# A change to a kernel

A Trainium2 kernel in Tile. Each change is traced through the code before it is run; then its result is given, and at the end why.

## The inputs

From the reference program:

~~~python
D_MODEL = 1024
BATCH = 1
SEQ = 256
DEPTH = 4
GRID_W = 64
CTX_LEN = 256
N_MIXERS = 3
D_FF = 4 * D_MODEL
EPS = 1e-6
GLA_HEADS = 4
GLA_KEY_DIM = D_MODEL // 2
GLA_VAL_DIM = D_MODEL
GLA_DK = GLA_KEY_DIM // GLA_HEADS
GLA_DV = GLA_VAL_DIM // GLA_HEADS
GLA_RANK = 16
GLA_TAU = 16.0
GLA_CHUNK = 64
CONV_WIDTH = 31
CONV_PAD = CONV_WIDTH // 2
ATTN_HEAD_DIM = 64
ATTN_Q_HEADS = D_MODEL // ATTN_HEAD_DIM
ATTN_KV_HEADS = 4
ATTN_GROUP = ATTN_Q_HEADS // ATTN_KV_HEADS
ATTN_Q_DIM = ATTN_Q_HEADS * ATTN_HEAD_DIM
ATTN_KV_DIM = ATTN_KV_HEADS * ATTN_HEAD_DIM
ATTN_BLOCK = 128
ATTN_SCALE = ATTN_HEAD_DIM ** -0.5
ROPE_THETA = 10000.0
N_GLA = (DEPTH + 2) // 3
N_CONV = (DEPTH + 1) // 3
N_ATTN = DEPTH // 3
kernel_name = "hybrid_gla_conformer_gqa_dit_trunk"
_drawn_inputs = setup_inputs
def setup_inputs(seed: int = 0) -> dict:
    key = jax.random.key(seed)
    ks = iter(jax.random.split(key, 40))
    D = D_MODEL
    def nrm(shape, scale):
        return jax.random.normal(next(ks), shape, jnp.float32) * scale
    return {
        "x": nrm((BATCH, SEQ, D), 1.0),
        "c": nrm((BATCH, D), 1.0),
        "ctx": nrm((BATCH, CTX_LEN, D), 1.0),
        "c_ctx": nrm((D,), 1.0),
        "w_mod": nrm((DEPTH, D, 6 * D), 0.5 * D ** -0.5),
        "b_mod": nrm((DEPTH, 6 * D), 0.01),
        "g_norm_mix": 1.0 + nrm((DEPTH, D), 0.02),
        "g_norm_mlp": 1.0 + nrm((DEPTH, D), 0.02),
        "w_mlp_in": nrm((DEPTH, D, D_FF), D ** -0.5),
        "w_mlp_out": nrm((DEPTH, D_FF, D), D_FF ** -0.5),
        "gla_w_in": nrm((N_GLA, D, 2 * GLA_KEY_DIM + 2 * GLA_VAL_DIM), D ** -0.5),
        "gla_w_g1": nrm((N_GLA, 2, D, GLA_RANK), D ** -0.5),
        "gla_w_g2": nrm((N_GLA, 2, GLA_RANK, GLA_KEY_DIM), GLA_RANK ** -0.5),
        "gla_b_g": nrm((N_GLA, 2, GLA_KEY_DIM), 0.1),
        "gla_g_head": 1.0 + nrm((N_GLA, GLA_DV), 0.02),
        "gla_w_out": nrm((N_GLA, GLA_VAL_DIM, D), GLA_VAL_DIM ** -0.5),
        "conv_w_pw1": nrm((N_CONV, D, 2 * D), D ** -0.5),
        "conv_b_pw1": nrm((N_CONV, 2 * D), 0.01),
        "conv_w_dw": nrm((N_CONV, CONV_WIDTH, D), CONV_WIDTH ** -0.5),
        "conv_b_dw": nrm((N_CONV, D), 0.01),
        "conv_ln_g": 1.0 + nrm((N_CONV, D), 0.02),
        "conv_ln_b": nrm((N_CONV, D), 0.01),
        "conv_w_pw2": nrm((N_CONV, D, D), D ** -0.5),
        "conv_b_pw2": nrm((N_CONV, D), 0.01),
        "attn_w_qkv": nrm((N_ATTN, D, ATTN_Q_DIM + 2 * ATTN_KV_DIM), D ** -0.5),
        "attn_g_q": 1.0 + nrm((N_ATTN, ATTN_HEAD_DIM), 0.02),
        "attn_g_k": 1.0 + nrm((N_ATTN, ATTN_HEAD_DIM), 0.02),
        "attn_w_out": nrm((N_ATTN, ATTN_Q_DIM, D), ATTN_Q_DIM ** -0.5),
    }
def setup_inputs(seed=0):
    import zlib
    import numpy as np
    out = dict(_drawn_inputs(seed))
    spreads = {}
    factors = {'g_norm_mix': 5.015,
     'g_norm_mlp': 3.285,
     'gla_b_g': 4.385,
     'gla_g_head': 8.0,
     'conv_b_pw1': 48.187,
     'conv_b_dw': 40.055,
     'conv_ln_g': 52.841,
     'conv_ln_b': 200.0,
     'conv_b_pw2': 64.0,
     'attn_g_q': 27.93,
     'attn_g_k': 31.069}
    for name, (base, spread) in spreads.items():
        noise = np.random.default_rng([zlib.crc32(name.encode()), seed]).standard_normal(out[name].shape)
        drawn = base * np.exp(spread * noise) if base else spread * noise
        out[name] = __import__('jax').numpy.asarray(drawn.astype(out[name].dtype))
    for name, factor in factors.items():
        out[name] = (out[name] * factor).astype(out[name].dtype)
    return out
~~~

## The kernel

This version passes the check below. Parts that the changes do not touch are left out, as marked.

~~~python
from contextlib import ExitStack
import concourse.bass as bass
import concourse.tile as tile
from concourse import mybir
from concourse._compat import with_exitstack
F32 = mybir.dt.float32
FR = mybir.dt.float32r
U8 = mybir.dt.uint8
ACTF = mybir.ActivationFunctionType
ALU = mybir.AluOpType
AX = mybir.AxisListType
P = 128
D = 1024
KD = 8
T = 512
N_CTX = 256
EPS = 1e-6
CH = 64
TAPS = 31
PAD = 15
HEAD_SCALE = 128.0 ** -0.5
ATT_SCALE = 0.125
TAU = 16.0
EXP_LN = "natural_log_exp_and_others"
C_GMIX, C_GMLP, C_BMOD = 0, 32, 64
C_BG = C_BMOD + 192
C_GH = C_BG + 16
C_BPW1 = C_GH + 4
C_BDW = C_BPW1 + 16
C_LNG = C_BDW + 8
C_LNB = C_LNG + 8
# ... lines 32 to 38 stand in the diff
    nc = tc.nc
    cst = ctx.enter_context(tc.tile_pool(name="cst", bufs=1))
    wp = ctx.enter_context(tc.tile_pool(name="wp", bufs=1))
    ap_ = ctx.enter_context(tc.tile_pool(name="acts", bufs=1))
    sm = ctx.enter_context(tc.tile_pool(name="small", bufs=1))
    pp = ctx.enter_context(tc.tile_pool(name="pp", bufs=1, space=bass.MemoryType.PSUM))
    act = nc.scalar.activation
    stt = nc.vector.scalar_tensor_tensor
# ... lines 47 to 58 stand in the diff
    par = cst.tile([P, N_PAR], F32, name="par")
    ident = cst.tile([P, P], F32, name="ident")
# ... lines 61 to 73 stand in the diff
    nc.sync.dma_start(out=cs, in_=io["cs"])
    nc.sync.dma_start(out=par, in_=io["par"])
    nc.sync.dma_start(out=ident, in_=io["ident"])
    def load_x():
        for k in range(KD):
            nc.sync.dma_start(out=x[:, k], in_=io["xt"][k])
# ... lines 80 to 113 stand in the diff
        hi = alloc(name="hi", dt=FR)
        act(out=hi[:, cols], in_=src, func=ACTF.Copy)
        lo = alloc(name="lo", dt=FR)
        tt(out=lo[:, cols], in0=src, in1=hi.bitcast(F32)[:, cols], op=ALU.subtract)
        return hi, lo
    def htile(name="h", dt=F32):
        return ap_.tile([P, T], dt, tag="h", name=name, bufs=16)
    def mm3(o, w, wsl, a, cols, first, last):
        wh, wl = w
        ah, al = a
        mm(out=o, lhsT=wh[:, wsl], rhs=ah[:, cols], start=first, stop=False)
        mm(out=o, lhsT=wh[:, wsl], rhs=al[:, cols], start=False, stop=False)
        mm(out=o, lhsT=wl[:, wsl], rhs=ah[:, cols], start=False, stop=last)
    def project(srcs, acts, cols, done, first=3):
        n = 0
        while n < len(srcs):
            many = first if n == 0 else 1
# ... lines 131 to 144 stand in the diff
                tok = slice(t * P, t * P + P)
                for i in range(2):
                    k = 2 * kk + i
                    ah, al = acts[k]
                    ws = slice(i * T, i * T + T)
# ... lines 150 to 167 stand in the diff
        for j in range(4):
            o = 16 * b + 4 * j
# ... lines 170 to 186 stand in the diff
        r = sm.tile([P, 64], F32, tag="rs_r", name="rs_r", bufs=3)[:, 0:n]
        act(out=r, in_=v, func=ACTF.Ln)
        act(out=r, in_=r, func=ACTF.Exp, scale=-0.5)
        a = sm.tile([P, 64], F32, tag="rs_a", name="rs_a", bufs=2)[:, 0:n]
        tt(out=a, in0=r, in1=r, op=ALU.mult)
# ... lines 192 to 205 stand in the diff
                   start=q == 0, stop=q == len(srcs) - 1)
        return ps
    def norm(gain, shift, streams=(0, 1)):
        lo_c, hi_c = streams[0] * N_CTX, streams[-1] * N_CTX + N_CTX
        cols = slice(lo_c, hi_c)
        acc = st("acc")
        for k in range(KD):
            if k == 0:
                act(out=acc[:, cols], in_=x[:, k, cols], func=ACTF.Square)
            else:
                sq = tmp("sq")
                act(out=sq[:, cols], in_=x[:, k, cols], func=ACTF.Square)
                tt(out=acc[:, cols], in0=acc[:, cols], in1=sq[:, cols], op=ALU.add)
        blocks = range(lo_c // P, hi_c // P)
        s = sums([acc], blocks)
        rs = spread(rsqrt(s[:, 0:len(blocks)], len(blocks), 1.0 / D), blocks)
        h = []
        for k in range(KD):
            u = tmp("u")
            hi, lo = htile("hhi", FR), htile("hlo", FR)
# ... lines 226 to 240 left out
    def mlp(i, streams=(0, 1)):
        cols = slice(streams[0] * N_CTX, streams[-1] * N_CTX + N_CTX)
# ... lines 243 to 254 left out
        def g_out(g):
            project([io["w_mlp_out"][i, 8 * g + m] for m in range(8)], [s_of[g, k] for k in range(8)],
                    cols, lambda m, p: residual(m, p, gate, streams), first=1)
        g_in(0)
        for g in range(1, 4):
            g_in(g)
            g_out(g - 1)
        g_out(3)
    def gla(i, j, last):
        h = norm(amix[i], modt[i][:, 0:8])
        qs = slice(N_CTX, T) if last else slice(0, T)
        q0 = qs.start
        oblk = (2, 3) if last else (0, 1, 2, 3)
# ... lines 268 to 281 stand in the diff
        z1 = hd("z1s")
        act(out=z1, in_=zp, func=ACTF.Copy)
        v = {}
        def v_group(cg):
            def done(ps):
                for t in range(4):
                    v[t, cg] = st("v")
# ... lines 289 to 299 stand in the diff
                m = tmp("gm")
                ts(out=m, in0=ps, scalar1=bg, scalar2=0.0, op0=ALU.add, op1=ALU.min)
                act(out=a, in_=a, func=ACTF.Exp, scale=-1.0)
                act(out=a, in_=a, func=ACTF.Ln, bias=1.0)
                tt(out=m, in0=m, in1=a, op=ALU.subtract)
                b = st("lg")
                rev = slice(None) if d == 0 else slice(None, None, -1)
                nc.vector.tensor_tensor_scan(out=b[:, rev], data0=mask, data1=m[:, rev], initial=0.0,
                                             op0=ALU.mult, op1=ALU.add)
                lg[d, hh] = b
        qk = {}
        def qk_head(hh):
            def dq(m, p):
                qk["q", hh] = p
            def dk(m, p):
                qk["k", hh] = p
            project([io["gla_q"][j, hh]], h, qs, dq, first=1)
            project([io["gla_k"][j, hh]], h, full, dk, first=1)
        rt = {}
        def r_tiles(ms):
            def done(n, p):
                rt[ms[n]] = st("r")
                act(out=rt[ms[n]][:, qs], in_=p[:, qs], func=ACTF.Silu)
# ... lines 323 to 329 stand in the diff
                b = lg[d, hh]
                e = hd("e")
                act(out=e, in_=b, func=ACTF.Exp, scale=1.0 / TAU)
                act(out=b, in_=b, func=ACTF.Exp, scale=-1.0 / TAU)
                ev = e.rearrange("p (c t) -> p c t", t=CH)
                el = ev[:, :, CH - 1:CH] if d == 0 else ev[:, :, 0:1]
                eb = sm.tile([P, 8, 1], F32, tag="eb", name="eb", bufs=4)
                nc.vector.tensor_copy(out=eb, in_=el)
                dec = sm.tile([P, 4], F32, tag="dec", name="dec", bufs=4)
                tt(out=dec, in0=eb[:, 0::2, 0], in1=eb[:, 1::2, 0], op=ALU.mult)
                qb = hd("qb")
                stt(out=qb[:, qs], in0=qp_[:, qs], scalar=HEAD_SCALE, in1=e[:, qs], op0=ALU.mult, op1=ALU.mult)
# ... lines 342 to 344 left out
                tt(out=kd.rearrange("p (c t) -> p c t", t=CH), in0=kb.rearrange("p (c t) -> p c t", t=CH),
                   in1=eb.to_broadcast([P, 8, CH]), op=ALU.mult)
                c1, c2 = (0, 1) if d == 0 else (1, 0)
                def half(tl, c, lo=0):
                    return tl.rearrange("p (b c t) -> p b c t", c=2, t=CH)[:, lo:, c]
                qx = e
                o0 = q0 // P
                ebv = eb.rearrange("p (b c) o -> p b c o", c=2)
                act(out=half(qx, c1, o0), in_=half(qb, c1, o0), func=ACTF.Copy)
                tt(out=half(qx, c2, o0), in0=half(qb, c2, o0),
                   in1=ebv[:, o0:, c1].to_broadcast([P, 4 - o0, CH]), op=ALU.mult)
                kx = b
# ... lines 357 to 363 stand in the diff
                act(out=kt[:, 0:3 * P], in_=pt[:, 0:3 * P], func=ACTF.Copy)
# ... lines 365 to 371 stand in the diff
                    if prev is None:
                        nc.vector.tensor_copy(out=s, in_=ps[:, 0:256])
                    else:
                        stt(out=s, in0=prev, scalar=dec[:, bl:bl + 1], in1=ps[:, 0:256],
                            op0=ALU.mult, op1=ALU.add)
# ... lines 377 to 385 stand in the diff
                for w, o0 in ((lo_, 0), (hi_, CH)):
                    mm(out=a_ps[o0:o0 + CH, o0:o0 + CH], lhsT=kf[:, w], rhs=qf[:, w], start=True, stop=True)
                    mm(out=a_ps[o0:o0 + CH, P:P + CH], lhsT=kr[:, w], rhs=qr[:, w], start=True, stop=True)
                mm(out=a_ps[0:CH, CH:P], lhsT=kdf[:, lo_], rhs=qf[:, hi_], start=True, stop=True)
                mm(out=a_ps[CH:P, 0:CH], lhsT=kdr[:, hi_], rhs=qr[:, lo_], start=True, stop=True)
                a = ap_.tile([P, P], F32, tag="a", name="a", bufs=2)
                tt(out=a, in0=a_ps[:, 0:P], in1=twice, op=ALU.mult)
                for o0 in (0, CH):
                    w = slice(o0, o0 + CH)
                    nc.vector.copy_predicated(out=a[w, w], mask=upper[w], data=a_ps[w, P:P + CH])
                for eh in range(2):
                    o = op[eh][:, t0:t0 + P]
                    sl = slice(P * eh, P * eh + P)
                    hs = sf.get(bl), sr.get(bl)
                    seq = [(v[bl, hh // 2][:, 256 * (hh % 2) + P * eh:256 * (hh % 2) + P * eh + P], a)]
                    if hs[0] is not None:
                        seq.append((hs[0][:, sl], qxf[:, t0:t0 + P]))
                    if hs[1] is not None:
# ... lines 404 to 416 stand in the diff
                y = tmp("y")
# ... lines 418 to 436 stand in the diff
        h = norm(amix[i], modt[i][:, 0:8])
        full = slice(0, T)
        cv = {}
        def glu(c):
            got = {}
            def done(n, p):
                if n == 0:
                    got["a"] = p
                else:
                    sg = tmp("sg")
                    act(out=sg, in_=p, func=ACTF.Sigmoid, bias=par[:, C_BPW1 + 8 + c:C_BPW1 + 9 + c])
                    u = st("u")
                    stt(out=u, in0=got["a"], scalar=par[:, C_BPW1 + c:C_BPW1 + c + 1], in1=sg,
                        op0=ALU.add, op1=ALU.mult)
                    got["u"] = u
            project([io["conv_pw1"][c], io["conv_pw1"][8 + c]], h, full, done, first=2)
            return got["u"]
        taps = [PAD] + [w for w in range(TAPS) if w != PAD]
        def spans(w):
            s = w - PAD
# ... lines 457 to 498 stand in the diff
            act(out=sq, in_=cv[c], func=ACTF.Square)
            us[c] = sq
            for b in range(4):
                mm(out=sps[:, b:b + 1], lhsT=cv[c][:, b * P:b * P + P], rhs=ones,
                   start=n == 0 and b == 0, stop=n == 7 and b == 3)
            if n == 0:
                sq_acc = st("sq_acc")
                nc.vector.tensor_copy(out=sq_acc, in_=sq)
            else:
                tt(out=sq_acc, in0=sq_acc, in1=sq, op=ALU.add)
        s2 = sums([sq_acc], range(4))
        mean = sm.tile([P, 4], F32, tag="ln_m", name="ln_m")
        ts(out=mean, in0=sps[:, 0:4], scalar1=1.0 / D, scalar2=None, op0=ALU.mult)
        var = sm.tile([P, 4], F32, tag="ln_v", name="ln_v")
        tt(out=var, in0=mean, in1=mean, op=ALU.mult)
        stt(out=var, in0=s2[:, 0:4], scalar=1.0 / D, in1=var, op0=ALU.mult, op1=ALU.subtract)
# ... lines 515 to 521 stand in the diff
            tt(out=cv[c], in0=cv[c], in1=ms, op=ALU.subtract)
            act(out=cv[c], in_=cv[c], func=ACTF.Silu, scale=par[:, C_LNG + c:C_LNG + c + 1],
                bias=par[:, C_LNB + c:C_LNB + c + 1])
            y.append(split(cv[c], htile))
        nc.scalar.preload_act_table_set(EXP_LN)
        def done(m, p):
            t = tmp("pw2")
            act(out=t, in_=p, func=ACTF.Identity, bias=par[:, C_BPW2 + m:C_BPW2 + m + 1])
            residual(m, t, modt[i][:, 16:24], (0, 1))
# ... lines 531 to 536 stand in the diff
        def heads(ps, a, n, t, r):
            q = tmp("qh")[:, 0:n * 64]
            q3 = q.rearrange("p (h e) -> p h e", e=64)
            tt(out=q3, in0=ps.rearrange("p (h e) -> p h e", e=64), in1=r.unsqueeze(2).to_broadcast([P, n, 64]),
               op=ALU.mult)
            if t < 2:
                tt(out=q3, in0=q3, in1=gqk[:, a].unsqueeze(1).to_broadcast([P, n, 64]), op=ALU.mult)
                return q
            w = tmp("qw")[:, 0:n * 64]
            w3 = w.rearrange("p (h e) -> p h e", e=64)
            for hf in range(2):
# ... lines 548 to 550 left out
            tt(out=q3, in0=q3, in1=ropeg[:, 0, a, t - 2].unsqueeze(1).to_broadcast([P, n, 64]), op=ALU.mult)
            tt(out=q, in0=q, in1=w, op=ALU.add)
            return q
        def rstd(ps, n, col0):
            ss = sm.tile([P, 32], F32, tag="ss", name="ss", bufs=2)[:, 0:4 * n]
            for t in range(4):
                sq = tmp("qsq")[:, 0:n * 64]
                act(out=sq, in_=ps[t][:, col0:col0 + n * 64], func=ACTF.Square)
                nc.vector.tensor_reduce(out=ss[:, t * n:t * n + n], in_=sq.rearrange("p (h e) -> p h e", e=64),
                                        axis=AX.X, op=ALU.add)
            return rsqrt(ss, 4 * n, 1.0 / 64)
        def done_kv(ps):
            r = rstd(ps, 4, 0)
            for t in range(4):
                vt[t] = ap_.tile([P, 256], F32, tag="state", name="vt", bufs=7)
                act(out=vt[t], in_=ps[t][:, 256:512], func=ACTF.Copy)
                kn = heads(ps[t][:, 0:256], 1, 4, t, r[:, t * 4:t * 4 + 4])
                kn2 = tmp("kn2")
# ... lines 569 to 575 stand in the diff
                    act(out=kt[c][:, t * P:t * P + P], in_=tp[:, c * P:c * P + P], func=ACTF.Copy)
        def done_q(cg):
            def done(ps):
# ... lines 579 to 585 stand in the diff
                        act(out=qt[4 * cg + c][:, t * P:t * P + P], in_=tp[:, c * P:c * P + P], func=ACTF.Copy)
            return done
# ... lines 588 to 657 stand in the diff
    import numpy as np
    f = {k: np.asarray(v) for k, v in inputs.items()}
    assert all(v.dtype == np.float32 for v in f.values())
    def units(w):
        k, m = w.shape
        return w.reshape(k // 1024, 8, P, m // P, P).transpose(0, 3, 2, 1, 4).reshape(-1, P, 1024)
    def units_tm(w):
        return w.reshape(4, 2, P, -1, T).transpose(3, 0, 2, 1, 4).reshape(-1, 4, P, 1024)
    def cols(v):
        return v.reshape(-1, P).T
# ... lines 668 to 670 left out
    cs = np.zeros((P, KD, 32), np.float32)
# ... lines 672 to 674 left out
    taps = f["conv_w_dw"][0].reshape(TAPS, KD, P).transpose(2, 1, 0).reshape(P, KD * TAPS)
# ... lines 676 to 706 left out
def kernel(**inputs):
# ... lines 708 to 712 left out
    io = {k: nc.dram_tensor(f"in_{k}", v.shape, mybir.dt.from_np(v.dtype), kind="ExternalInput").ap()
# ... lines 714 to 719 left out
~~~

## The check

Each version is built for the chip and then run in the instruction-level simulator with its race detector on. The run must end, and the outputs must be finite and agree with the reference within bounds. A version can fail by a data race, a semaphore race, a deadlock, NaN or inf, wrong values, a read of memory that it has not written, or a refusal by the build. The simulator fills memory that was never written with NaN and refuses most reads of bytes that still belong to an earlier tile. Tile gives a tile its slot at its first write; tiles of one tag take their slots in the order in which the code first writes them, while other ready work may be reordered; a deadlock over slots is found when the kernel is built. The race detector takes semaphore waits and drains, with what follows from them, as order. Queue order serves between TensorE's matmuls and transposes, except in the row-tile case below; on another engine it does not order a compute instruction's write after an earlier compute instruction's read, whatever the distance. It also counts as data races, when nothing orders them, two engines on one PSUM bank and 32-partition quadrant, reads included; two matmuls from different row tiles of one tiling mode into one bank and quadrant; and two Pool instructions in which different Q7 cores both read or both write the same 16 partitions, the cores being counted from each operand's start partition. A wait on an engine's compute instruction covers its earlier compute instructions. Most reads of SBUF or PSUM bytes last written under another tensor's name are refused, padding included.

## Change 1, to the kernel above

~~~diff
--- before.py
+++ after.py
@@ -32,7 +32,12 @@
 C_BPW2 = C_LNB + 8
 C_TAP = C_BPW2 + 8
 N_PAR = C_TAP + 8 * TAPS
-PE_CONV = (5, 6)
+N_BANK = {"pj": 3, "ox": 1, "w": 2, "nr": 1, "md": 1}
+N_BUF = {"raw": 3, "whi": 4, "wlo": 4, "mod": 2}
+PE_CONV = (5, 6, 7)
+DVE_TAPS = 11
+N_ST = 39
+LAG = 2
 CONV_ORDER = (0, 1, 2, 3, 4, 5, 6, 7)
 @with_exitstack
 def kernel_body(ctx: ExitStack, tc: tile.TileContext, io, out, depth=8):
@@ -47,12 +52,16 @@
     tt = nc.vector.tensor_tensor
     ts = nc.vector.tensor_scalar
     mm = nc.tensor.matmul
-    def bank(name="ps"):
-        return pp.tile([P, T], F32, tag="ps", name=name, bufs=8)
+    def bank(name, tag):
+        return pp.tile([P, T], F32, tag=tag, name=name, bufs=N_BANK[tag])
+    turn = [0]
+    def dense(name="ps"):
+        turn[0] += 1
+        return bank(name, ("pj", "pj", "pj", "ox")[turn[0] % 4])
     def tmp(name="tmp", w=T):
         return ap_.tile([P, w], F32, tag="tmp", name=name, bufs=4)
     def st(name="st", dt=F32):
-        return ap_.tile([P, T], dt, tag="st", name=name, bufs=36)
+        return ap_.tile([P, T], dt, tag="st", name=name, bufs=N_ST)
     hd = st
     x = cst.tile([P, KD, T], F32, name="x")
     cs = cst.tile([P, KD, 32], F32, name="cs")
@@ -61,13 +70,8 @@
     ones = cst.tile([P, 1], F32, name="ones")
     avg = cst.tile([P, P], F32, name="avg")
     eps = cst.tile([P, 1], F32, name="eps")
-    mask = cst.tile([P, T], F32, name="mask")
     upper = cst.tile([P, CH], U8, name="upper")
     twice = cst.tile([P, P], F32, name="twice")
-    g2w = cst.tile([P, 2, 2, P], F32, name="g2w")
-    rope = cst.tile([P, 2, 2, 32], F32, name="rope")
-    gqk = cst.tile([P, 2, 64], F32, name="gqk")
-    ropeg = cst.tile([P, 2, 2, 2, 64], F32, name="ropeg")
     modt = [cst.tile([P, 48, 2], F32, name=f"mod{i}") for i in range(4)]
     amix = [cst.tile([P, 8, 2], F32, name=f"amix{i}") for i in range(4)]
     amlp = [cst.tile([P, 8, 2], F32, name=f"amlp{i}") for i in range(4)]
@@ -80,34 +84,28 @@
     nc.vector.memset(ones, 1.0)
     nc.vector.memset(avg, 1.0 / P)
     nc.vector.memset(eps, EPS)
-    nc.vector.memset(mask, 1.0)
-    nc.vector.memset(mask.rearrange("p (c t) -> p c t", t=CH)[:, :, 0:1], 0.0)
     nc.vector.tensor_scalar(out=twice, in0=ident, scalar1=1.0, scalar2=None, op0=ALU.add)
     act(out=cs, in_=cs, func=ACTF.Silu)
     nc.scalar.preload_act_table_set(EXP_LN)
     def load_late():
-        nc.sync.dma_start(out=g2w, in_=io["g2w"])
         up = sm.tile([P, CH], F32, tag="up", name="up")
         nc.sync.dma_start(out=up, in_=io["upper"])
         nc.vector.tensor_copy(out=upper, in_=up)
-        nc.sync.dma_start(out=rope, in_=io["rope"])
-        nc.sync.dma_start(out=gqk, in_=io["gqk"])
-        for a in range(2):
-            for t in range(2):
-                for hf in range(2):
-                    o = slice(32 * hf, 32 * hf + 32)
-                    tt(out=ropeg[:, 0, a, t, o], in0=gqk[:, a, o], in1=rope[:, 0, t], op=ALU.mult)
-                    w = slice(32 - 32 * hf, 64 - 32 * hf)
-                    stt(
-                        out=ropeg[:, 1, a, t, o], in0=gqk[:, a, w], scalar=-1.0 if hf == 0 else 1.0,
-                        in1=rope[:, 1, t], op0=ALU.mult, op1=ALU.mult,
-                    )
+    fill = []
+    rate = [1]
+    def filler(n=1):
+        for _ in range(n):
+            if fill:
+                fill.pop(0)()
+    def drain():
+        while fill:
+            fill.pop(0)()
     def unit(ap):
-        raw = wp.tile([P, 1024], F32, tag="raw", name="raw", bufs=3)
+        raw = wp.tile([P, 1024], F32, tag="raw", name="raw", bufs=N_BUF["raw"])
         nc.sync.dma_start(out=raw, in_=ap)
-        hi = wp.tile([P, 1024], FR, tag="whi", name="whi", bufs=4)
+        hi = wp.tile([P, 1024], FR, tag="whi", name="whi", bufs=N_BUF["whi"])
         act(out=hi, in_=raw, func=ACTF.Copy)
-        lo = wp.tile([P, 1024], FR, tag="wlo", name="wlo", bufs=4)
+        lo = wp.tile([P, 1024], FR, tag="wlo", name="wlo", bufs=N_BUF["wlo"])
         tt(out=lo, in0=raw, in1=hi.bitcast(F32), op=ALU.subtract)
         return hi, lo
     def split(src, alloc, cols=slice(0, T)):
@@ -131,14 +129,15 @@
             group = list(range(n, min(n + many, len(srcs))))
             n += len(group)
             ws = [unit(srcs[m]) for m in group]
-            ps = [bank() for _ in group]
+            ps = [dense() for _ in group]
             for k in range(KD):
                 for w, p in zip(ws, ps):
                     mm3(p[:, cols], w, slice(k * P, k * P + P), acts[k], cols, k == 0, k == KD - 1)
             for m, p in zip(group, ps):
                 done(m, p)
+                filler(rate[0])
     def project_tm(srcs, acts, tiles, done):
-        ps = {t: bank() for t in tiles}
+        ps = {t: dense() for t in tiles}
         for kk in range(4):
             wh, wl = unit(srcs[kk])
             for t in tiles:
@@ -150,18 +149,22 @@
                     mm(out=ps[t], lhsT=ah[:, tok], rhs=wh[:, ws], start=k == 0, stop=False)
                     mm(out=ps[t], lhsT=al[:, tok], rhs=wh[:, ws], start=False, stop=False)
                     mm(out=ps[t], lhsT=ah[:, tok], rhs=wl[:, ws], start=False, stop=k == KD - 1)
+            filler(rate[0])
         done(ps)
-    def mod_block(i, b):
-        ps = bank("modps")
-        for n, k in ((n, k) for n in range(2) for k in range(KD)):
-            raw = wp.tile([P, 1024], F32, tag="mod", name="modraw", bufs=2)
-            nc.sync.dma_start(out=raw, in_=io["w_mod"][i, b, n, k])
-            for j in range(4):
-                mm(out=ps[32 * j:32 * j + 32, 256 * n:256 * n + 256], lhsT=cs[:, k],
-                   rhs=raw[:, j * 256:j * 256 + 256], start=k == 0, stop=k == KD - 1)
+    staging = ("mod", "raw", "whi", "wlo")
+    def mod_chunk(i, b, n, k, got, tag):
+        if n == 0 and k == 0:
+            got["ps"] = bank("modps", "md")
+        ps = got["ps"]
+        raw = wp.tile([P, 1024], F32, tag=tag, name="modraw", bufs=N_BUF[tag])
+        nc.sync.dma_start(out=raw, in_=io["w_mod"][i, b, n, k])
+        for j in range(4):
+            mm(out=ps[32 * j:32 * j + 32, 256 * n:256 * n + 256], lhsT=cs[:, k],
+               rhs=raw[:, j * 256:j * 256 + 256], start=k == 0, stop=k == KD - 1)
+    def mod_end(i, b, got):
         sb = tmp("modsb")
-        act(out=sb, in_=ps, func=ACTF.Copy)
-        pt = bank("modpt")
+        act(out=sb, in_=got["ps"], func=ACTF.Copy)
+        pt = bank("modpt", "w")
         for q in range(4):
             nc.tensor.transpose(pt[:, q * P:q * P + P], sb[:, q * P:q * P + P], ident)
         v = pt.rearrange("p (q j r) -> p j q r", q=4, j=4)
@@ -170,17 +173,25 @@
             tt(out=modt[i][:, o:o + 4, :], in0=v[:, j, :, 0:2],
                in1=par[:, C_BMOD + 48 * i + o:C_BMOD + 48 * i + o + 4].unsqueeze(2).to_broadcast([P, 4, 2]),
                op=ALU.add)
+        if b == 0:
+            mod_gain(amix[i], i, 1, C_GMIX)
+        if b == 2:
+            mod_gain(amlp[i], i, 4, C_GMLP)
+    def mod_steps(i, blocks=(0, 1, 2), tags=("mod",)):
+        steps = []
+        for b in blocks:
+            got = {}
+            for n in range(2):
+                for k in range(KD):
+                    tag = tags[len(steps) % len(tags)]
+                    steps.append(lambda b=b, n=n, k=k, got=got, tag=tag: mod_chunk(i, b, n, k, got, tag))
+            last = steps.pop()
+            steps.append(lambda last=last, b=b, got=got: (last(), mod_end(i, b, got)))
+        return steps
     def mod_gain(dst, i, chunk, gcol):
         stt(out=dst, in0=modt[i][:, 8 * chunk:8 * chunk + 8, :], scalar=1.0,
             in1=par[:, gcol + 8 * i:gcol + 8 * i + 8].unsqueeze(2).to_broadcast([P, 8, 2]),
             op0=ALU.add, op1=ALU.mult)
-    def mod(i, blocks=(0, 1, 2)):
-        for b in blocks:
-            mod_block(i, b)
-            if b == 0:
-                mod_gain(amix[i], i, 1, C_GMIX)
-            if b == 2:
-                mod_gain(amlp[i], i, 4, C_GMLP)
     def rsqrt(src, n, scale, var=None):
         v = sm.tile([P, 64], F32, tag="rs_v", name="rs_v", bufs=2)[:, 0:n]
         ts(out=v, in0=src, scalar1=scale, scalar2=EPS, op0=ALU.mult, op1=ALU.add)
@@ -192,14 +203,14 @@
         stt(out=a, in0=a, scalar=-0.5, in1=v, op0=ALU.mult, op1=ALU.mult)
         stt(out=r, in0=a, scalar=1.5, in1=r, op0=ALU.add, op1=ALU.mult)
         return r
-    def spread(cols, blocks):
-        ps = bank("rows")
+    def spread(cols, blocks, tag="nr"):
+        ps = bank("rows", tag)
         for n, b in enumerate(blocks):
             mm(out=ps[:, b * P:b * P + P], lhsT=cols[:, n:n + 1].to_broadcast([P, P]), rhs=ident,
                start=True, stop=True)
         return ps
     def sums(srcs, blocks):
-        ps = bank("sums")
+        ps = bank("sums", "w")
         for n, b in enumerate(blocks):
             for q, s in enumerate(srcs):
                 mm(out=ps[:, n:n + 1], lhsT=s[:, b * P:b * P + P], rhs=ones,
@@ -268,14 +279,14 @@
         full = slice(0, T)
         graw = sm.tile([P, KD, 32], F32, tag="graw", name="graw")
         nc.sync.dma_start(out=graw, in_=io["gla_g1"][j])
-        gh = wp.tile([P, KD, P], FR, tag="whi", name="gh", bufs=4)
-        gl = wp.tile([P, KD, P], FR, tag="wlo", name="gl", bufs=4)
+        gh = wp.tile([P, KD, P], FR, tag="whi", name="gh", bufs=N_BUF["whi"])
+        gl = wp.tile([P, KD, P], FR, tag="wlo", name="gl", bufs=N_BUF["wlo"])
         gb = graw.unsqueeze(2).to_broadcast([P, KD, 4, 32])
         for k in range(KD):
             act(out=gh[:, k].rearrange("p (c r) -> p c r", c=4), in_=gb[:, k], func=ACTF.Copy)
             tt(out=gl[:, k].rearrange("p (c r) -> p c r", c=4), in0=gb[:, k],
                in1=gh.bitcast(F32)[:, k].rearrange("p (c r) -> p c r", c=4), op=ALU.subtract)
-        zp = bank("z1")
+        zp = dense("z1")
         gw = (gh.rearrange("p k m -> p (k m)"), gl.rearrange("p k m -> p (k m)"))
         for k in range(KD):
             mm3(zp, gw, slice(k * P, k * P + P), h[k], full, k == 0, k == KD - 1)
@@ -289,11 +300,17 @@
                     act(out=v[t, cg], in_=ps[t], func=ACTF.Copy)
             project_tm([io["gla_v"][j, cg, kk] for kk in range(4)], h, range(4), done)
         lg = {}
-        def gates(hh):
-            for d in range(2):
-                ps = bank("zg")
-                mm(out=ps, lhsT=g2w[32 * hh:32 * hh + 32, j, d], rhs=z1[32 * hh:32 * hh + 32],
+        g2w = st("g2w").rearrange("p (d m) -> p d m", m=P)
+        nc.sync.dma_start(out=g2w[:, 0:2], in_=io["g2w"][:, j])
+        mask = st("mask")
+        nc.vector.memset(mask, 1.0)
+        nc.vector.memset(mask.rearrange("p (c t) -> p c t", t=CH)[:, :, 0:1], 0.0)
+        def gates(d):
+            zs = [bank("zg", tag) for tag in ("w", "w", "nr", "ox")]
+            for hh, ps in enumerate(zs):
+                mm(out=ps, lhsT=g2w[32 * hh:32 * hh + 32, d], rhs=z1[32 * hh:32 * hh + 32],
                    start=True, stop=True)
+            for hh, ps in enumerate(zs):
                 bg = par[:, C_BG + 8 * j + 4 * d + hh:C_BG + 8 * j + 4 * d + hh + 1]
                 a = tmp("ga")
                 act(out=a, in_=ps, func=ACTF.Abs, bias=bg)
@@ -323,7 +340,7 @@
             project([io["gla_r"][j, m] for m in ms], h, qs, done, first=1)
             nc.scalar.preload_act_table_set(EXP_LN)
         y_of = {}
-        def head(hh):
+        def prep(hh):
             qp_, kp_ = qk["q", hh], qk["k", hh]
             dirs = []
             for d in range(2):
@@ -357,7 +374,7 @@
                 act(out=half(kx, c2), in_=half(kd, c2), func=ACTF.Copy)
                 tt(out=half(kx, c1), in0=half(kd, c1), in1=ebv[:, :, c2].to_broadcast([P, 4, CH]), op=ALU.mult)
                 order = (0, 1, 2, 3) if d == 0 else (1, 0, 3, 2)
-                pt = bank("kxT")
+                pt = bank("kxT", "w")
                 for n, bl in enumerate(order[:3]):
                     nc.tensor.transpose(pt[:, n * P:n * P + P], kx[:, bl * P:bl * P + P], ident)
                 kt = st("kt")
@@ -365,7 +382,7 @@
                 states = {}
                 prev = None
                 for n, bl in enumerate(order[:3]):
-                    ps = bank("sps")
+                    ps = bank("sps", "w")
                     mm(out=ps[:, 0:256], lhsT=kt[:, n * P:n * P + P],
                        rhs=v[bl, hh // 2][:, 256 * (hh % 2):256 * (hh % 2) + 256], start=True, stop=True)
                     s = ap_.tile([P, 256], F32, tag="state", name="state", bufs=7)
@@ -377,9 +394,13 @@
                     prev = s
                     states[order[n + 1]] = s
                 dirs.append((qb, kb, kd, qx, states))
-            op = [bank("o0"), bank("o1")]
+            dirs_of[hh] = dirs
+        dirs_of, o_of = {}, {}
+        def core(hh):
+            dirs = dirs_of.pop(hh)
+            op = [bank("o0", "nr"), bank("o1", "md")]
             for bl in oblk:
-                a_ps = bank("a")
+                a_ps = bank("a", "w")
                 t0 = bl * P
                 lo_, hi_ = slice(t0, t0 + CH), slice(t0 + CH, t0 + P)
                 (qf, kf, kdf, qxf, sf), (qr, kr, kdr, qxr, sr) = dirs
@@ -404,13 +425,18 @@
                         seq.append((hs[1][:, sl], qxr[:, t0:t0 + P]))
                     for n, (l_, r_) in enumerate(seq):
                         mm(out=o, lhsT=l_, rhs=r_, start=n == 0, stop=n == len(seq) - 1)
+            o_of[hh] = [st("o"), st("o")]
+            for eh in range(2):
+                act(out=o_of[hh][eh][:, qs], in_=op[eh][:, qs], func=ACTF.Copy)
+        def finish(hh):
+            op = o_of.pop(hh)
             sqs = []
             for eh in range(2):
                 sq = tmp("osq")
                 act(out=sq[:, qs], in_=op[eh][:, qs], func=ACTF.Square)
                 sqs.append(sq)
             s = sums(sqs, oblk)
-            rs = spread(rsqrt(s[:, 0:len(oblk)], len(oblk), 1.0 / 256), oblk)
+            rs = spread(rsqrt(s[:, 0:len(oblk)], len(oblk), 1.0 / 256), oblk, "w")
             for eh in range(2):
                 r = rt[2 * hh + eh]
                 tt(out=r[:, qs], in0=r[:, qs], in1=rs[:, qs], op=ALU.mult)
@@ -418,19 +444,25 @@
                 stt(out=y[:, qs], in0=op[eh][:, qs], scalar=par[:, C_GH + 2 * j + eh:C_GH + 2 * j + eh + 1],
                     in1=r[:, qs], op0=ALU.mult, op1=ALU.mult)
                 y_of[2 * hh + eh] = split(y[:, qs], htile, qs)
+        gates(0)
+        gates(1)
         v_group(0)
         v_group(1)
-        for hh in range(4):
-            gates(hh)
-        r_tiles([0, 1, 2, 3, 4, 5, 6, 7])
+        r_tiles([0, 1, 2, 3])
         qk_head(0)
+        prep(0)
+        qk_head(1)
+        drain()
         for hh in range(4):
             if hh < 3:
-                qk_head(hh + 1)
-            head(hh)
+                prep(hh + 1)
+            core(hh)
+            if hh < 2:
+                qk_head(hh + 2)
+            if hh == 1:
+                r_tiles([4, 5, 6, 7])
+            finish(hh)
         streams = (1,) if last else (0, 1)
-        if i == 0:
-            mod(0, (1, 2))
         project([io["gla_out"][j, m] for m in range(8)], [y_of[k] for k in range(8)], qs,
                 lambda m, p: residual(m, p, modt[i][:, 16:24], streams))
     def conv(i):
@@ -457,42 +489,51 @@
             return max(0, -s), min(N_CTX, N_CTX - s), s
         def depthwise(c, u):
             bdw = par[:, C_BDW + c:C_BDW + c + 1]
-            acc = st("cv")
             u3 = u.rearrange("p (z t) -> p z t", z=2)
-            a3 = acc.rearrange("p (z t) -> p z t", z=2)
-            if c in PE_CONV:
-                ps = bank("cvps")
-                p3 = ps.rearrange("p (z t) -> p z t", z=2)
-                for n, w in enumerate(taps):
-                    dg = sm.tile([P, P], F32, tag="dg", name="dg", bufs=4)
-                    nc.gpsimd.tensor_scalar(
-                        out=dg, in0=ident, scalar1=par[:, C_TAP + c * TAPS + w:C_TAP + c * TAPS + w + 1],
-                        scalar2=None, op0=ALU.mult)
-                    lo, hi, s = spans(w)
-                    mm(out=p3[:, :, lo:hi], lhsT=dg, rhs=u3[:, :, lo + s:hi + s],
-                       start=n == 0, stop=n == TAPS - 1)
-                act(out=acc, in_=ps, func=ACTF.Identity, bias=bdw)
-            else:
-                for n, w in enumerate(taps):
-                    wt = par[:, C_TAP + c * TAPS + w:C_TAP + c * TAPS + w + 1]
-                    lo, hi, s = spans(w)
-                    if n == 0:
-                        ts(out=acc, in0=u, scalar1=wt, scalar2=bdw, op0=ALU.mult, op1=ALU.add)
-                    else:
-                        stt(out=a3[:, :, lo:hi], in0=u3[:, :, lo + s:hi + s], scalar=wt, in1=a3[:, :, lo:hi],
-                            op0=ALU.mult, op1=ALU.add)
-            return acc
+            got = {}
+            def tap(w):
+                return par[:, C_TAP + c * TAPS + w:C_TAP + c * TAPS + w + 1]
+            def on_pe(n, w):
+                if n == 0:
+                    got["ps"] = bank("cvps", "w")
+                dg = sm.tile([P, P], F32, tag="dg", name="dg", bufs=4)
+                nc.gpsimd.tensor_scalar(out=dg, in0=ident, scalar1=tap(w), scalar2=None, op0=ALU.mult)
+                lo, hi, s = spans(w)
+                mm(out=got["ps"].rearrange("p (z t) -> p z t", z=2)[:, :, lo:hi], lhsT=dg,
+                   rhs=u3[:, :, lo + s:hi + s], start=n == 0, stop=n == TAPS - 1)
+                if n == TAPS - 1:
+                    cv[c] = st("cv")
+                    act(out=cv[c], in_=got["ps"], func=ACTF.Identity, bias=bdw)
+            def on_dve(n, w):
+                lo, hi, s = spans(w)
+                if n == 0:
+                    cv[c] = st("cv")
+                    ts(out=cv[c], in0=u, scalar1=tap(w), scalar2=bdw, op0=ALU.mult, op1=ALU.add)
+                else:
+                    a3 = cv[c].rearrange("p (z t) -> p z t", z=2)
+                    stt(out=a3[:, :, lo:hi], in0=u3[:, :, lo + s:hi + s], scalar=tap(w), in1=a3[:, :, lo:hi],
+                        op0=ALU.mult, op1=ALU.add)
+            f = on_pe if c in PE_CONV else on_dve
+            return [lambda n=n, w=w: f(n, w) for n, w in enumerate(taps)]
         us = {}
-        for c in CONV_ORDER:
+        todo = []
+        for n, c in enumerate(CONV_ORDER):
             us[c] = glu(c)
+            todo += depthwise(c, us[c]) if c not in PE_CONV else []
+            for _ in range(DVE_TAPS if n else 0):
+                if todo:
+                    todo.pop(0)()
         nc.scalar.preload_act_table_set(EXP_LN)
-        for c in CONV_ORDER:
-            cv[c] = depthwise(c, us[c])
-        ps = bank("mean0")
+        pe_todo = [f for c in PE_CONV for f in depthwise(c, us[c])]
+        while todo or pe_todo:
+            for q in (todo, pe_todo):
+                if q:
+                    q.pop(0)()
+        ps = bank("mean0", "nr")
         mm(out=ps, lhsT=avg, rhs=cv[CONV_ORDER[0]], start=True, stop=True)
         m0 = st("m0")
         act(out=m0, in_=ps, func=ACTF.Copy)
-        sps = bank("lnsum")
+        sps = bank("lnsum", "pj")
         for n, c in enumerate(CONV_ORDER):
             tt(out=cv[c], in0=cv[c], in1=m0, op=ALU.subtract)
             sq = tmp("lnsq")
@@ -515,7 +556,7 @@
         r = rsqrt(var, 4, 1.0)
         tt(out=mean, in0=mean, in1=r, op=ALU.mult)
         rs = spread(r, range(4))
-        ms = spread(mean, range(4))
+        ms = spread(mean, range(4), "ox")
         y = []
         for c in range(KD):
             tt(out=cv[c], in0=cv[c], in1=rs, op=ALU.mult)
@@ -531,6 +572,18 @@
         project([io["conv_pw2"][m] for m in range(8)], y, full, done)
     def attn(i):
         h = norm(amix[i], modt[i][:, 0:8])
+        gqk = sm.tile([P, 2, 64], F32, name="gqk")
+        nc.sync.dma_start(out=gqk, in_=io["gqk"])
+        rope = sm.tile([P, 2, 2, 32], F32, name="rope")
+        nc.sync.dma_start(out=rope, in_=io["rope"])
+        ropeg = st("ropeg").rearrange("p (x a t e) -> p x a t e", x=2, a=2, t=2)
+        for a in range(2):
+            for t in range(2):
+                for hf in range(2):
+                    o, w = slice(32 * hf, 32 * hf + 32), slice(32 - 32 * hf, 64 - 32 * hf)
+                    tt(out=ropeg[:, 0, a, t, o], in0=gqk[:, a, o], in1=rope[:, 0, t], op=ALU.mult)
+                    stt(out=ropeg[:, 1, a, t, o], in0=gqk[:, a, w], scalar=-1.0 if hf == 0 else 1.0,
+                        in1=rope[:, 1, t], op0=ALU.mult, op1=ALU.mult)
         qt = [st("qt") for _ in range(8)]
         kt = [st("ktT") for _ in range(4)]
         vt = {}
@@ -569,7 +622,7 @@
                 act(out=kn2.rearrange("p (h z e) -> p h z e", z=2, e=64),
                     in_=kn.rearrange("p (h e) -> p h e", e=64).unsqueeze(2).to_broadcast([P, 4, 2, 64]),
                     func=ACTF.Copy)
-                tp = bank("kT")
+                tp = bank("kT", "w")
                 for c in range(4):
                     nc.tensor.transpose(tp[:, c * P:c * P + P], kn2[:, c * P:c * P + P], ident)
                 for c in range(4):
@@ -579,7 +632,7 @@
                 r = rstd(ps, 8, 0)
                 for t in range(4):
                     qn = heads(ps[t], 0, 8, t, r[:, t * 8:t * 8 + 8])
-                    tp = bank("qT")
+                    tp = bank("qT", "w")
                     for c in range(4):
                         nc.tensor.transpose(tp[:, c * P:c * P + P], qn[:, c * P:c * P + P], ident)
                     for c in range(4):
@@ -588,70 +641,98 @@
         project_tm([io["attn_qkv"][2, kk] for kk in range(4)], h, range(4), done_kv)
         for cg in range(2):
             project_tm([io["attn_qkv"][cg, kk] for kk in range(4)], h, range(4), done_q(cg))
-        y = {}
+        y = [(htile("yh", FR), htile("yl", FR)) for _ in range(8)]
         ev = [0]
-        def group(kv, z):
-            nk = 2 if z == 0 else 4
-            pT = [[st("pT") for _ in range(nk)] for _ in range(2)]
-            for hp in range(2):
-                for t in range(2):
-                    q0 = z * N_CTX + t * P
-                    sc = [bank("sc"), bank("sc")]
-                    for par_ in range(2):
-                        rows = slice(64 * par_, 64 * par_ + 64)
-                        mm(out=sc[par_][:, 0:nk * P], lhsT=qt[2 * kv + hp][rows, q0:q0 + P],
-                           rhs=kt[kv][rows, 0:nk * P], start=True, stop=True)
-                    for par_ in range(2):
-                        s = sc[par_][:, 0:nk * P]
-                        mx = sm.tile([P, 1], F32, tag="mx", name="mx", bufs=4)
-                        nc.vector.tensor_reduce(out=mx, in_=s, axis=AX.X, op=ALU.max)
-                        ts(out=mx, in0=mx, scalar1=-ATT_SCALE, scalar2=None, op0=ALU.mult)
-                        p = hd("p")[:, 0:nk * P]
-                        sm_ = sm.tile([P, 1], F32, tag="smx", name="smx", bufs=4)
-                        act(out=p, in_=s, func=ACTF.Exp, scale=ATT_SCALE, bias=mx, accum_out=sm_)
-                        nc.vector.reciprocal(out=sm_, in_=sm_)
-                        ts(out=p, in0=p, scalar1=sm_, scalar2=None, op0=ALU.mult)
-                        tp = bank("pTp")
-                        for c in range(nk):
-                            nc.tensor.transpose(tp[:, c * P:c * P + P], p[:, c * P:c * P + P], ident)
-                        c0 = hp * 256 + t * P
-                        for c in range(nk):
-                            ev[0] += 1
-                            if ev[0] % 2:
-                                act(out=pT[par_][c][:, c0:c0 + P], in_=tp[:, c * P:c * P + P], func=ACTF.Copy)
-                            else:
-                                nc.vector.tensor_copy(out=pT[par_][c][:, c0:c0 + P], in_=tp[:, c * P:c * P + P])
-            o = bank("o")
-            for c in range(nk):
-                for par_ in range(2):
-                    mm(out=o[64 * par_:64 * par_ + 64], lhsT=vt[c][:, kv * 64:kv * 64 + 64], rhs=pT[par_][c],
-                       start=c == 0, stop=c == nk - 1)
-            cols = slice(z * N_CTX, z * N_CTX + N_CTX)
-            for hp in range(2):
-                k = 2 * kv + hp
-                if k not in y:
-                    y[k] = (htile("yh", FR), htile("yl", FR))
-                hi, lo = y[k]
-                src = o[:, hp * 256:hp * 256 + 256]
-                act(out=hi[:, cols], in_=src, func=ACTF.Copy)
-                tt(out=lo[:, cols], in0=src, in1=hi.bitcast(F32)[:, cols], op=ALU.subtract)
-        for kv in range(4):
-            for z in (1, 0):
-                group(kv, z)
-        project([io["attn_out"][m] for m in range(8)], [y[k] for k in range(8)], slice(0, T),
+        def evac(dst, src):
+            ev[0] += 1
+            if ev[0] % 2:
+                act(out=dst, in_=src, func=ACTF.Copy)
+            else:
+                nc.vector.tensor_copy(out=dst, in_=src)
+        def scores(q0, hp, nk, den):
+            kv = hp // 2
+            sc = [dense("sc"), dense("sc")]
+            for b in range(2):
+                rows = slice(64 * b, 64 * b + 64)
+                mm(out=sc[b][:, 0:nk * P], lhsT=qt[hp][rows, q0:q0 + P], rhs=kt[kv][rows, 0:nk * P],
+                   start=True, stop=True)
+            ps = []
+            for b in range(2):
+                s = sc[b][:, 0:nk * P]
+                mx = sm.tile([P, 1], F32, tag="mx", name="mx", bufs=8)
+                nc.vector.tensor_reduce(out=mx, in_=s, axis=AX.X, op=ALU.max)
+                ts(out=mx, in0=mx, scalar1=-ATT_SCALE, scalar2=None, op0=ALU.mult)
+                p = st("p")
+                n = (2 * hp + b) % 8
+                act(out=p[:, 0:nk * P], in_=s, func=ACTF.Exp, scale=ATT_SCALE, bias=mx,
+                    accum_out=den[:, n:n + 1])
+                ps.append(p)
+            return ps
+        def values(ps, hp, nk, o):
+            kv = hp // 2
+            pts = []
+            for p in ps:
+                tp = bank("pTp", "w")
+                for c in range(nk):
+                    nc.tensor.transpose(tp[:, c * P:c * P + P], p[:, c * P:c * P + P], ident)
+                pT = st("pT")
+                evac(pT[:, 0:nk * P], tp[:, 0:nk * P])
+                pts.append(pT)
+            for b in range(2):
+                n = (2 * hp + b) % 8
+                for c in range(nk):
+                    mm(out=o[:, n * 64:n * 64 + 64], lhsT=pts[b][:, c * P:c * P + P],
+                       rhs=vt[c][:, kv * 64:kv * 64 + 64], start=c == 0, stop=c == nk - 1)
+        def heads_out(q0, half, o, den):
+            nc.vector.reciprocal(out=den, in_=den)
+            on = tmp("on")
+            tt(out=on.rearrange("p (h e) -> p h e", e=64), in0=o.rearrange("p (h e) -> p h e", e=64),
+               in1=den.unsqueeze(2).to_broadcast([P, 8, 64]), op=ALU.mult)
+            tp = bank("oT", "w")
+            for c in range(4):
+                nc.tensor.transpose(tp[:, c * P:c * P + P], on[:, c * P:c * P + P], ident)
+            for c in range(4):
+                hi, lo = y[4 * half + c]
+                src = tp[:, c * P:c * P + P]
+                act(out=hi[:, q0:q0 + P], in_=src, func=ACTF.Copy)
+                tt(out=lo[:, q0:q0 + P], in0=src, in1=hi.bitcast(F32)[:, q0:q0 + P], op=ALU.subtract)
+        items = [(t, half, n) for half in range(2) for t in (2, 3, 0, 1) for n in range(4)]
+        acc = {}
+        pend = []
+        def second(item, ps):
+            t, half, n = item
+            o, den = acc[t, half]
+            values(ps, 4 * half + n, 2 if t < 2 else 4, o)
+            if n == 3:
+                heads_out(t * P, half, o, den)
+        for num, item in enumerate(items):
+            t, half, n = item
+            if n == 0:
+                acc[t, half] = (bank("o", ("nr", "md")[num // 4 % 2]),
+                                sm.tile([P, 8], F32, tag="den", name="den", bufs=3))
+            pend.append((item, scores(t * P, 4 * half + n, 2 if t < 2 else 4, acc[t, half][1])))
+            if len(pend) > LAG:
+                second(*pend.pop(0))
+        while pend:
+            second(*pend.pop(0))
+        project([io["attn_out"][m] for m in range(8)], y, slice(0, T),
                 lambda m, p: residual(m, p, modt[i][:, 16:24], (0, 1)))
-    mod_block(0, 0)
-    mod_gain(amix[0], 0, 1, C_GMIX)
     load_x()
+    for f in mod_steps(0, (0,), staging):
+        f()
     load_late()
     steps = [
         lambda: gla(0, 0, False), lambda: mlp(0), lambda: conv(1), lambda: mlp(1),
         lambda: attn(2), lambda: mlp(2), lambda: gla(3, 1, True), lambda: mlp(3, (1,)),
     ]
     for n in range(depth):
+        if n == 0:
+            fill.extend(mod_steps(0, (1, 2)))
+        rate[0] = 2 if n == 0 else 1
+        if n in (1, 3, 5) and depth > n + 1:
+            fill.extend(mod_steps((n + 1) // 2))
         steps[n]()
-        if n % 2 == 0 and n < 6 and depth > n + 1:
-            mod(n // 2 + 1)
+        drain()
     for k in range(KD):
         nc.sync.dma_start(out=out[k], in_=x[:, k, N_CTX:T] if depth == 8 else x[:, k])
 def layout(inputs):
~~~

### Trace

**Step 1. The diff, hunk by hunk.**
- Constants: per-tag PSUM counts `N_BANK`, staging counts `N_BUF`, a third `PE_CONV` channel, `N_ST = 39`, `LAG = 2`.
- `bank(name, tag)` and `dense()` replace one tag of 8 banks by pj/ox/w/nr/md; `st` goes from 36 to 39 slots.
- `mask`, `g2w`, `rope`, `gqk`, `ropeg` leave `cst`.
- `fill`, `filler` and `drain` are added; `project` and `project_tm` take `dense()` and call `filler`.
- `mod` becomes `mod_steps`, `mod_chunk` (bank md; tags mod/raw/whi/wlo) and `mod_end` (bank w).
- `spread` takes a tag (default nr); `sums` uses w.
- `gla`: `g2w` and `mask` become `st` tiles; `gates(d)` runs four heads on w, w, nr, ox; `head` is split into `prep`, `core` and `finish`, in a new order.
- `conv`: taps become lists of closures; banks w, nr, pj, ox.
- `attn`: rope tables are built locally; scores, values and output are pipelined.
- Main: fill lists per layer, then `drain()`.

**Step 2. PSUM total.** 3 + 1 + 2 + 1 + 1 = 8 banks of [128, 512] fp32, 2 KiB each. The Trainium skill's PSUM page gives 8 banks per partition. The total fits exactly.

**Step 3. SBUF growth.** `cst` loses 2048 (`mask`) + 2048 (`g2w`) + 512 (`rope`) + 512 (`gqk`) + 2048 (`ropeg`) = 7168 B per partition. Three more `st` slots add 6144, and `rope` and `gqk` in `sm` add 1024. `den` and the extra `mx` slots replace `smx` for a small remainder. Growth is about a hundred bytes, and the full total cannot be formed from the printed lines.

**Step 4. Can `dense` starve?** Four consecutive turns always give three pj and one ox, so `project_tm` with four tiles fits. In the first `gla`, `zp` is turn 1, `v` takes 2–9, the first `r_tiles` 10–13, `qk_head(0)` 14 and 15, `qk_head(1)` 16 and 17, `qk_head(2)` 18 and 19, `qk_head(3)` 20 and 21, and the second `r_tiles` 22–25. The risky case is `qk["q",3]` or `qk["k",3]` sitting in ox while an r tile wants ox. Turns 20 and 21 have remainders 0 and 1, both pj; turns 22, 24 and 25 can share the third pj slot and 23 takes ox. This does not jam.

**Step 5. Gates.** The four matmuls read rows 32·hh, so they are four row tiles. Their outputs are w, w, nr and ox, four different banks, so the cross-row-tile collision named on the PSUM page does not arise. `g2w[:, 0:2]` is written by the DMA and `mask` by two memsets, under those names, before they are read. `z1` is written by `act(out=z1, in_=zp...)`. Clean.

**Step 6. md between mod and core.** `op = [bank("o0", "nr"), bank("o1", "md")]` could wait on a half-filled `modps`. `drain()` stands before the `for hh` loop and empties `fill`, which ends each block with `mod_end`. That closes it.

**Step 7. `st` slots in `gla`.** Before `prep(0)`: 8 lg, 8 v, 4 r = 20. A `prep` leaves e, qb, kb and kd per direction (taking kb and kd as `hd` tiles; lines 342–344 are left out) and ends two lg tiles, because `kx = b` is last read by the transposes. After `prep(0)`: 20 + 8 − 2 = 26. During `prep(1)`, the second direction peaks at 29 + 5 = 34, and 32 remain. `core(0)` adds two `o` tiles, giving 34. The limit is 39, so this tag suffices.

**Step 8. `state` slots in `gla`.** The context line is unchanged: `s = ap_.tile([P, 256], F32, tag="state", name="state", bufs=7)`. Each direction runs `for n, bl in enumerate(order[:3])`, and every trip makes one state.
- d = 0: order (0,1,2,3), states keyed 1, 2, 3.
- d = 1: order (1,0,3,2), states keyed 0, 3, 2.

So one `prep` leaves 6 live tiles, kept in `dirs` and read by `hs = sf.get(bl), sr.get(bl)`. With `oblk` = 0..3 in the first layer, all six are read, and only in `core`. The old `head` consumed its six before the next head began, so 7 was enough.

Now the order is `prep(0)`, `qk_head(1)`, `drain()`, then at hh = 0 `prep(1)` and only after it `core(0)`. State writes by number: `prep(0)` writes 1–6. `prep(1)`, d = 0, n = 0 writes 7, the last free slot. At n = 1, state 8 needs a slot, and the only possible releases are reads in `core(0)`. (Tile 7 is itself kept for `core(1)`.)

**Step 9. Could the scheduler run `core(0)` early?** Its data does not depend on `prep(1)`, so reordering might rescue it. Its first product goes to `a_ps = bank("a", "w")`, and tag w has two banks, first written in code order. `prep(1)` writes w tiles earlier in code: kxT (d = 0), sps n = 0, sps n = 1, sps n = 2, kxT (d = 1) and so on.
- sps n = 0 is read into state 7 and freed.
- sps n = 1 is written, and its reader is `stt(out=s, in0=prev, ... in1=ps[:, 0:256])`, which writes state 8 and cannot start. That w bank stays held.
- sps n = 2 takes the other w bank. Its reader writes state 9, behind state 8.
- kxT for d = 1 is next on w and finds no bank. `a_ps` of `core(0)` is behind it.

Can any `prep(0)` state be freed without `a_ps`? The state matmuls in `seq` follow the `(v..., a)` term into the same `o`, with `start=n == 0` on that term, and `a` is written from `a_ps` by `tt(out=a, in0=a_ps...)`. No state is released first.

The cycle is state 8 → `core(0)` reads → `a` → `a_ps` → a w bank → sps n = 1 read → state 8.

**Step 10. Remaining places.** In `conv`, `cvps` holds one w bank per PE channel in turn, and DVE and PE taps interleave without a mutual wait. `todo` and `pe_todo` both finish before `mean0`. In `attn`, each group in `o` completes its c loop before the next `start`, so a cleared bit does no harm to finished sums. The p tiles waiting under `LAG` fit in `st`. `vt` uses four `state` slots. None of these is met before the cycle.

**Step 11. Weighing.** The shortage is in the first layer, does not depend on timing, and is fixed by counts: 12 live states are demanded against 7, with the w order preventing early consumption. Slots are assigned while the kernel is built, so the build should report the deadlock before any simulation. No earlier refusal was found in the printed lines. The forecast is a deadlock over `state` and w slots between `prep(1)` and `core(0)`.

Verdict before the run: it deadlocks (chance of passing: 3 in 100).

### Result

The version deadlocked.

~~~text
DeadlockException: Deadlock detected!
Tile dg_5942 (needed by I-5943, InstTensorScalarPtr from kernel.py::500) is waiting for a slot of tag 'dg' (without tag= or offset=, a tile's tag is its name) of pool 'small' (bufs=4); all of that tag's slots are held by dg_5926, dg_5930, dg_5934, dg_5938.
Tile modraw_2701 (needed by I-2702, InstDMACopy from kernel.py::160) is waiting for a slot of tag 'mod' of pool 'wp' (bufs=2); all of that tag's slots are held by modraw_2673, modraw_2687.
Tile state_1311 (needed by I-1312, InstTensorScalarPtr from kernel.py::392) is waiting for a slot of tag 'state' (without tag= or offset=, a tile's tag is its name) of pool 'acts' (bufs=7); all of that tag's slots are held by state_1139, state_1143, state_1147, state_1174, state_1178, state_1182, state_1307.
Tile kxT_1334 (needed by I-1335, InstMatmult from kernel.py::379) is waiting for a slot of tag 'w' of pool 'pp' (bufs=2); all of that tag's slots are held by sps_1309, sps_1313.
Tile ps_1733 (needed by I-1734, InstMatmult from kernel.py::122) is waiting for a slot of tag 'pj' of pool 'pp' (bufs=3); all of that tag's slots are held by ps_1428, ps_1671, ps_1702.
Tile ps_1766 (needed by I-1767, InstMatmult from kernel.py::122) is waiting for a slot of tag 'ox' of pool 'pp' (bufs=1); all of that tag's slots are held by ps_1459.
Tile whi_2195 (needed by I-2196, InstActivation from kernel.py::107) is waiting for a slot of tag 'whi' (without tag= or offset=, a tile's tag is its name) of pool 'wp' (bufs=4); all of that tag's slots are held by whi_1729, whi_1762, whi_1795, whi_1828.
Tile raw_2292 (needed by I-2293, InstDMACopy from kernel.py::105) is waiting for a slot of tag 'raw' (without tag= or offset=, a tile's tag is its name) of pool 'wp' (bufs=3); all of that tag's slots are held by raw_2193, raw_2199, raw_2205.
If the tiles on a line above must be live at the same time, raise bufs= for their tag or give some of them another tag.
  line 797, in kernel: with tile.TileContext(nc) as tc:
~~~

## Trying a fix

Steps 8 and 9 found it: `state_1311` is state 8, behind six tiles of `prep(0)` and `state_1307`, while `kxT_1334` waits on `sps_1309` and `sps_1313`. The tag must hold 12, at `vt` too; `N_ST` must fall to pay for 5120 B.

~~~diff
--- before.py
+++ after.py
@@ -37,5 +37,5 @@
 PE_CONV = (5, 6, 7)
 DVE_TAPS = 11
-N_ST = 39
+N_ST = 36
 LAG = 2
 CONV_ORDER = (0, 1, 2, 3, 4, 5, 6, 7)
@@ -386,5 +386,5 @@
                     mm(out=ps[:, 0:256], lhsT=kt[:, n * P:n * P + P],
                        rhs=v[bl, hh // 2][:, 256 * (hh % 2):256 * (hh % 2) + 256], start=True, stop=True)
-                    s = ap_.tile([P, 256], F32, tag="state", name="state", bufs=7)
+                    s = ap_.tile([P, 256], F32, tag="state", name="state", bufs=12)
                     if prev is None:
                         nc.vector.tensor_copy(out=s, in_=ps[:, 0:256])
@@ -616,5 +616,5 @@
             r = rstd(ps, 4, 0)
             for t in range(4):
-                vt[t] = ap_.tile([P, 256], F32, tag="state", name="vt", bufs=7)
+                vt[t] = ap_.tile([P, 256], F32, tag="state", name="vt", bufs=12)
                 act(out=vt[t], in_=ps[t][:, 256:512], func=ACTF.Copy)
                 kn = heads(ps[t][:, 0:256], 1, 4, t, r[:, t * 4:t * 4 + 4])
~~~

Twelve slots hold two heads' states, so `prep(1)` finishes. Space: 5120 B more, 6144 less, below the passing kernel. Step 7's peak of 34 fits 36, and `mlp` is unchanged from a kernel with 36. The `y_of` splits of `finish(0)` must wait on tag `h` until `r_tiles([4, 5, 6, 7])` has read `h`; two `tmp` slots remain and nothing between needs them. A race or fault later in the kernel may still be hidden. Chance of passing: 80 in 100.

The patched version passed the check.

The pass confirms that twelve `state` slots and 36 `st` slots suffice for the check; the patched version was not run on a chip. The patch cures the fault and keeps `prep(hh + 1)` ahead of `core(hh)`. It gives up the three `st` slots that the change added. The `vt` edit and the claims that the tag "must hold 12" and that `N_ST` "must fall" were not tested alone, and the `st` peak of 34 rests on left-out lines. By the printed lines, "must hold 12" is too strict: with 11 slots only the last state of `prep(1)` would wait, its `sps` would hold one w bank, and `a_ps` of `core(0)` could take the other and let a state be freed.

## Why change 1 failed

Tiles of one tag take slots in code order, and a slot returns only after its tile's last use. A tag with fewer slots than the tiles that the order of the code keeps live deadlocks unless later work that frees a slot can run first. Here it could not: `core(0)` needed a w bank queued behind `prep(1)`. The rule follows from the terms of the check. Before the change, `head` consumed its own six states before the next head had to write any, so 7 slots sufficed.

On a chip. The build stops while the instructions are being ordered, so no program exists and nothing reaches a chip.

The trace in hindsight. The trace's forecast was right, by the true cause; steps 8 and 9 decided it. Step 8's words "only in `core`" are loose: `stt(out=s, in0=prev, ...)` in `prep` also reads four of the six states, but their last reads are in `core`, so the count stands.

Step 7 rests on left-out lines for `kb` and `kd`, step 3 forms no total, and step 10 gives no count for "fit in `st`". The patched version has the same pipeline with a tighter `st` tag, so its pass settles the doubts of steps 7 and 10 for the simulator. It does not settle step 3: three fewer `st` slots and five more `state` slots make it 6144 − 5120 = 1024 B per partition smaller than the failing version.

The trace did not weigh tag `h`. In the first layer all its 16 slots hold `h` when `finish(0)` comes to its splits, and `r_tiles([4, 5, 6, 7])` reads `h` later in the code. The order of the code alone would block there; reordering of ready work lets it through.

To carry over. When a loop is re-ordered so that one stage runs an iteration ahead of its consumer, recount the live tiles of every tag that crosses the two stages, including tags whose `bufs` the change leaves alone. Then check whether the consumer needs a slot queued behind the blocked producer.
